# A change to a kernel

A Trainium2 kernel in raw Bass. Each change is traced through the code before it is run; then its result is given, and at the end why.

## The inputs

From the reference program:

~~~python
D_MODEL = 1024
BATCH = 1
SEQ = 128
DEPTH = 1
DEC_BATCH = 1
DEC_SEQ = 512
PAST_LEN = 128
GRID_W = 64
HEAD_DIM = 64
N_Q_HEADS = 8
N_KV_HEADS = 2
GQA_GROUP = N_Q_HEADS // N_KV_HEADS
D_ATTN = N_Q_HEADS * HEAD_DIM
D_KV = N_KV_HEADS * HEAD_DIM
RWKV_HEAD = 64
N_RWKV_HEADS = 8
D_RWKV = N_RWKV_HEADS * RWKV_HEAD
DECAY_LORA = 32
AAA_LORA = 32
GATE_LORA = 96
D_RWKV_IN = 3 * D_RWKV + 2 * DECAY_LORA + 2 * AAA_LORA + GATE_LORA
D_IN = D_ATTN + 2 * D_KV + D_RWKV_IN
D_MIX = D_ATTN + D_RWKV
RWKV_SPLITS = [D_RWKV, 2 * D_RWKV, 3 * D_RWKV, 3 * D_RWKV + 2 * DECAY_LORA, 3 * D_RWKV + 2 * DECAY_LORA + 2 * AAA_LORA]
N_GROUPS = 4
EXPERTS_PER_GROUP = 4
N_EXPERTS = N_GROUPS * EXPERTS_PER_GROUP
TOP_K_FINE = 2
D_EXPERT = 512
Q_BLOCK = 128
ROPE_THETA = 10000.0
NORM_EPS = 1e-6
GN_EPS = 64e-5
DECAY_SCALE = 0.6065306597
kernel_name = 'hymba_gqa_rwkv7_hmoe_diffusion_step'
~~~

The reference program's inputs, by name, type and shape:

~~~text
x_prompt: float32 [1, 128, 1024]
x_sample: float32 [1, 512, 1024]
cache_k: float32 [1, 1, 128, 2, 64]
cache_v: float32 [1, 1, 128, 2, 64]
state_rwkv: float32 [1, 1, 2, 8, 64, 64]
c: float32 [1, 1024]
c_ctx: float32 [1024]
w_mod: float32 [1, 1024, 6144]
b_mod: float32 [1, 6144]
norm1_g: float32 [1, 1024]
norm2_g: float32 [1, 1024]
w_in: float32 [1, 1024, 2528]
mu_shift: float32 [1, 2, 1760]
q_norm_g: float32 [1, 64]
k_norm_g: float32 [1, 64]
w0: float32 [1, 2, 512]
w_lora_up: float32 [1, 2, 32, 512]
a0: float32 [1, 2, 512]
a_lora_up: float32 [1, 2, 32, 512]
g_lora_up: float32 [1, 96, 512]
k_k: float32 [1, 512]
k_a: float32 [1, 512]
r_k: float32 [1, 8, 64]
ln_x_g: float32 [1, 512]
ln_x_b: float32 [1, 512]
w_out: float32 [1, 1024, 1024]
router_c: float32 [1, 1024, 4]
router_c_b: float32 [1, 4]
router_f: float32 [1, 1024, 16]
router_f_b: float32 [1, 16]
exp_gate: float32 [1, 16, 1024, 512]
exp_up: float32 [1, 16, 1024, 512]
exp_down: float32 [1, 16, 512, 1024]
~~~

## The kernel

This version passes the check below. Parts that the changes do not touch are left out, as marked.

~~~python
from contextlib import ExitStack
import numpy as np
import concourse.bass as bass
from concourse import mybir
F32 = mybir.dt.float32
I32 = mybir.dt.int32
ACT = mybir.ActivationFunctionType
ALU = mybir.AluOpType
AX = mybir.AxisListType
P = 128
D = 1024
KT = D // P
T_CTX, T_LAT = 128, 512
T = T_CTX + T_LAT
NTT = T // P
# ... lines 16 to 21 left out
D_RWKV = 512
NC4 = D_RWKV // P
# ... lines 24 to 26 left out
C = 64
NCH = T // C
DS = 0.6065306597
NG, EPG, NE = 4, 4, 16
FE = 512
# ... lines 32 to 37 stand in the diff
SPARE_ROW = NE * T
EPS = 1e-6
GN_EPS = 64e-5
GRID_W = 64
BIG = 3.0e38
_CONST = {}
def _const_cols():
    at = 0
    for name, n in (("ident", P), ("sel", 2 * P), ("istack", C), ("upto", 2 * P), ("blockones", P),
                    ("spare", P), ("eye32", 32), ("eye16", 256),
                    ("rope_c", 4 * HD), ("rope_s", 4 * HD), ("nsel", 40), ("bsel", NTT * P),
                    ("ones", P), ("stricttri", P), ("prio", 4), ("tile_iota", NE), ("expert_row", NE),
                    ("tie", NE), ("rank_of", NE), ("cap_rows", NE), ("out_row", NE), ("gain_rows", 1)):
# ... lines 51 to 61 stand in the diff
    q = np.arange(P)
    half, pos = q // C, q % C
    put("ident", np.eye(P))
    put("istack", pos[:, None] == np.arange(C)[None])
# ... lines 66 to 71 left out
    s, t = pos[:, None], np.arange(C)[None]
    later = np.stack([(t > s), (t < s)], 1).astype(np.float32)
    incl = np.stack([(t >= s), (t <= s)], 1).astype(np.float32)
    cross = (s // 32 != t // 32).astype(np.float32)[:, None]
# ... lines 76 to 81 stand in the diff
    inv = (10000.0 ** (-np.arange(0, hh, 2, dtype=np.float32) / hh)).astype(np.float32)
    tok = np.arange(T_LAT)
    rc = np.zeros((T_LAT, HD), np.float32)
    rs = np.zeros((T_LAT, HD), np.float32)
# ... lines 86 to 108 left out
class Chain:
    def __init__(self, eng, sem):
        self.eng, self.sem, self.n = eng, sem, 0
    def __call__(self, ins):
        self.n += 1
        ins.then_inc(self.sem, 1)
        self.eng.wait_ge(self.sem, self.n)
def build(nc, x_prompt, x_sample, cache_k, cache_v, state_rwkv, c, c_ctx, w_mod, b_mod, norm1_g, norm2_g, w_in,
# ... lines 117 to 120 left out
    with ctx:
        phase_sems = []
        def sem(name):
            one = nc.alloc_semaphore(name)
            phase_sems.append(one)
            return one
        top = [0]
        arena = ctx.enter_context(nc.sbuf_tensor("arena", [P, 53000], F32))
        ps = ctx.enter_context(nc.psum_tensor("ps", [P, 8, 512], F32))
        def view(at, *shape):
            n = int(np.prod(shape))
            assert at + n <= 53000, (at, n)
            v = arena[:, at:at + n]
            if len(shape) == 1:
                return v
            names = "abcdef"[:len(shape)]
            return v.rearrange("p (%s) -> p %s" % (" ".join(names), " ".join(names)), **dict(zip(names, shape)))
# ... lines 138 to 149 left out
        ident, istack, ones, blockones = cst("ident"), cst("istack"), cst("ones"), cst("blockones")
        stricttri = cst("stricttri")
        eye32 = cst("eye32")
        mask_s = view(_CONST["bsel"][0], 2, 2, 2 * C)
# ... lines 154 to 161 left out
        LORA_AT = top[0]
# ... lines 163 to 171 left out
        wsel = take(2, NTT)
        slot_f = take(2, NTT)
        COND_AT = top[0]
        cond32 = take(KT, 35)
        vcache = take(P)
        back_i = ctx.enter_context(nc.sbuf_tensor("back_i", [P, 2 * NTT], I32))
# ... lines 178 to 180 left out
        CB = top[0]
        rws = view(CB, NET, T)
        qk = view(CB + NET * T, NTT, D_ATTN + D_KV)
        vv = view(CB + NET * T + NTT * (D_ATTN + D_KV), NTT, D_KV)
        R = CB + NET * T + NTT * D_QKV
# ... lines 186 to 192 stand in the diff
        xs = view(at, NTT, D); at += NTT * D
        shift1 = view(at, 2, D); gain1 = view(at + 2 * D, 2, D); at += 4 * D
        ring = view(at, 3, KT, 512); at += 3 * KT * 512
        hT = view(at, KT, T); at += KT * T
# ... lines 197 to 204 left out
        z_set, z_done = sem("ztile_set"), nc.alloc_semaphore("zero_done")
        ZERO_BEHIND = {6: range(0, 7), 7: (7,), 8: (8,), 9: (9,), 10: (10,)}
        ZERO_LATE = range(11, NE)
        def zero_region(sp, e, ztile):
            sp.dma_start(xg_d[e * T:(e + 1) * T, :].rearrange("(p b) (h n) -> p (b h) n", p=P, n=512),
                         ztile.unsqueeze(1).to_broadcast([P, 2 * NTT, 512])).then_inc(z_done, 16)
# ... lines 211 to 222 left out
        def chunk_of(what):
            kind, j = what
# ... lines 225 to 251 left out
        at = max(at, MIX_SUMS_END)
# ... lines 253 to 264 left out
        sq = qn
# ... lines 266 to 302 left out
        with nc.Block() as block:
            @block.sync
            def _(sp):
                for n, (what, slot) in enumerate(order1):
                    src, w = chunk_of(what)
                    if held_by[what]:
                        kind, j = held_by[what]
# ... lines 310 to 339 left out
            def _(pool):
                pool.memset(cond32, 0.0).then_inc(cond_zero, 1)
                pool.memset(raw, 0.0).then_inc(raw_zero, 1)
                pool.memset(ztile, 0.0).then_inc(z_set, 1)
                pool.wait_ge(h_ok, 1)
                for dst, src in small:
                    pool.dma_start(dst, src, allow_slow_non_contiguous=True).then_inc(ld_small, 16)
                for z in range(2):
                    pool.dma_start(lora_w[64 * z:64 * z + 32, :], w_lora_up[0, z]).then_inc(ld_small, 16)
                    pool.dma_start(lora_w[64 * z + 32:64 * z + 33, :], w0[0, z].unsqueeze(0)).then_inc(ld_small, 16)
                    for g in range(2):
                        pool.dma_start(lora_a[64 * g + 32 * z:64 * g + 32 * z + 32, :], a_lora_up[0, z]).then_inc(ld_small, 16)
                for g in range(2):
                    for cc in range(2):
                        pool.dma_start(brow2[4 * cc:4 * cc + 4, g, :], b_mod[0, 2048 * (1 + g):2048 * (2 + g)].rearrange(
                            "(j n) -> j n", n=512)).then_inc(ld_brow[g], 16)
                pool.wait_ge(h_ok, NTT)
                pool.memset(g2row[0:8, :], 1.0).then_inc(g2_ones, 1)
                pool.wait_ge(g2_ones, 1)
                for cc in range(2):
                    pool.dma_start(g2row[4 * cc:4 * cc + 2, :], norm2_g[0].rearrange("(j n) -> j n", n=512)).then_inc(ld_g2, 16)
# ... lines 361 to 585 left out
            def _(pe):
# ... lines 587 to 599 left out
                def h_turn(tt):
                    pe.wait_ge(h_ok, tt + 1)
                    if tt >= 2:
                        pe.wait_ge(hT_ok, tt - 1)
                    b = 2 * (tt % 2)
                    for k in range(KT):
                        mm = pe.transpose(ps[:, b + k // 4, (k % 4) * P:(k % 4 + 1) * P], htmp[:, tt % 2, k * P:(k + 1) * P], ident)
                    mm.then_inc(hT_mm, 1)
# ... lines 608 to 701 left out
        at = CHM + 8 * NC4 * T
# ... lines 703 to 708 left out
        zrow = view(53000 - 512, 512)
# ... lines 710 to 791 left out
        EARLY = 11
        first_mm, first_out, ld_mask = sem("first_diag_mm"), sem("first_diag_ok"), sem("ld_mask")
        ROUND = ((0, 1, 2), (3, 4))
        PV = 6
        with nc.Block() as block:
            @block.sync
            def _(sp):
                sp.wait_ge(z_again, 1)
# ... lines 800 to 807 stand in the diff
                for u in range(2):
# ... lines 809 to 815 stand in the diff
                def bonus_sums(c4):
                    pe.wait_ge(rk_ok, c4 + 1)
                    if c4:
# ... lines 819 to 945 left out
            def _(act):
# ... lines 947 to 954 left out
                def key_factors(c4):
                    act.wait_ge(siga_ok, 2 * c4 + 2)
                    for z in range(2):
                        act.activation(part(z, K_, c4), part(z, B_, c4), ACT.Identity, bias=ka1v[:, c4:c4 + 1],
                                       scale=kav[:, c4:c4 + 1]).then_inc(kf_ok, 1)
                def exps(n, p):
# ... lines 961 to 964 left out
                    last = C - 1 if z == 0 else 0
# ... lines 966 to 1138 left out
            def _(pool):
                nc.clear_and_free_semaphores(phase_sems)
# ... lines 1141 to 1224 left out
        with nc.Block() as block:
# ... lines 1226 to 1255 left out
            def _(pool):
                for s in range(STEPS):
                    if s >= 2:
                        pool.wait_ge(y_mm, s - 1)
                    u = UV[s % 2]
                    if s:
                        pool.wait_ge(u_zero, 2 * s)
                    for w in range(2):
                        for jh in range(2):
                            c_ = chunk_at(w ^ jh, s)
                            heads = rows(vt, c_ % 2)[:, c_ // 2].rearrange("q p j n -> q (p j) n")
                            pool.tensor_copy(rows(u, 1 - w)[:, w, jh::2], heads[:, jh::2]).then_inc(ld_v[s % 2], 1)
                            pool.wait_ge(ld_v[s % 2], 4 * (s // 2) + 2 * w + jh + 1)
                    for w in range(2):
                        if s or w:
                            pool.wait_ge(u_zero, 2 * s + w)
                        pool.memset(rows(u, w)[:, w], 0.0).then_inc(u_zero, 1)
                    if s == 0:
                        pool.wait_ge(u_zero, 2)
                        pool.memset(states[0], 0.0).then_inc(zeroed, 1)
                        pool.wait_ge(zeroed, 1)
            @block.tensor
            def _(pe):
# ... lines 1279 to 1289 left out
                def inner(s):
# ... lines 1291 to 1294 left out
                    for p in range(2):
                        for j in range(NC4):
                            h = p * NC4 + j
                            for z in range(2):
                                X = (T1 if z == 0 else T2)[g % 2]
# ... lines 1300 to 1583 left out
        XS = 53000 - NTT * D
        xs2 = view(XS, NTT, D)
        gate2 = view(XS - 2 * D, 2, D)
        RING, PIECE = XS - 2 * D - 9 * KT * FE, KT * FE
# ... lines 1588 to 1591 left out
        wg = [view(RING + j * PIECE, KT, FE) for j in (1, 7, 5)]
        wu = [view(RING + j * PIECE, KT, FE) for j in (2, 3, 6)]
        wd = [view(RING + j * PIECE, 4, D) for j in (8, 4, 0)]
        assert CB + HALF + 4 * D <= RING + PIECE and CB + 2 * HALF <= RING + PIECE and RING + 3 * PIECE <= CHM
        assert CHM + 2 * KT * 512 <= RING + 6 * PIECE and CHM + (NCH + 4) * CHUNK + HALF <= RING + 8 * PIECE
        ld_g, ld_u, ld_d = ([sem(f"{n}_{u}") for u in range(3)] for n in ("ld_gate_w", "ld_up_w", "ld_down_w"))
        ld_xg, y_st = [sem("ld_xg_0"), sem("ld_xg_1")], sem("y_stored")
# ... lines 1599 to 1608 left out
        xg = [view(P, D), view(CB + D, D)]
        SEGS = [[] for _ in range(NR)]
        FIRST_ROUND, LAST_ROUND = [], []
# ... lines 1612 to 1628 left out
        def small_view(*shape):
            v = view(lv[0], *shape)
            lv[0] += int(np.prod(shape))
            assert lv[0] <= LORA_AT + 4 * D_RWKV
            return v
        gmean, gvar = small_view(NCH * NC4), small_view(NCH * NC4)
        logits = small_view(NTT, NG + NE)
        mxc, m2c, gsum, m1f, m2f, e2 = (small_view(NTT) for _ in range(6))
# ... lines 1637 to 1645 left out
        sq, sq2 = small_view(NE, NE), small_view(NE, NE)
        plan_f, over_f = small_view(2, NE), small_view(1 + 2 * NOV)
        back_f, limit_f = small_view(2, NTT), small_view(2, NTT)
# ... lines 1649 to 1661 left out
        with nc.Block() as block:
# ... lines 1663 to 1685 left out
            def _(pool):
                for b, (t0, t1) in enumerate(BATCHES):
                    pool.wait_ge(slot_ok, b + 1)
                    for tt in range(t0, t1):
                        for r in range(2):
                            pool.indirect_dma_start(
                                out=xg_d, out_offset=bass.IndirectOffsetOnAxis(ap=slot_i[:, r * NTT + tt:r * NTT + tt + 1], axis=0),
                                in_=h2[tt], in_offset=None).then_inc(scattered[b], 16)
# ... lines 1694 to 1755 left out
            def _(pe):
# ... lines 1757 to 1802 left out
                def route_logits(tt):
                    cc = 0 if tt == 0 else 1
# ... lines 1805 to 1860 left out
            def _(dve):
# ... lines 1862 to 1893 left out
                def routing_weights():
                    dve.wait_ge(ld_cols, 64)
                    for cc in range(2):
                        ins = dve.tensor_tensor(shift_w[:, cc], router, mod_cols[:, 1, cc].unsqueeze(2).to_broadcast([P, KT, NG + NE]), ALU.mult)
                    ins.then_inc(rw_ok, 1)
                    for cc in range(2):
                        ins = dve.tensor_tensor(route_w[:, cc], router, mod_cols[:, 0, cc].unsqueeze(2).to_broadcast([P, KT, NG + NE]), ALU.mult)
                    ins.then_inc(rw_ok, 1)
                def base_row():
                    dve.wait_ge(base_mm, 1)
                    both = ps[:, 1, 160:160 + 2 * KT * (NG + NE)].rearrange("p (c k n) -> p c n k", c=2, k=KT)
                    for cc in range(2):
                        ins = dve.tensor_reduce(base[:, cc], both[:, cc], AX.X, ALU.add)
                    ch(ins)
                    ch(dve.tensor_tensor(base, base, rbias.unsqueeze(1).to_broadcast([P, 2, NG + NE]), ALU.add))
                def residual(tt, halves=(0, 1)):
                    cc = 0 if tt == 0 else 1
# ... lines 1911 to 1914 left out
                    for half in halves:
                        cols = slice(512 * half, 512 * half + 512)
                        dve.wait_ge(mix_mm, 2 * tt + 1 + half)
                        ch(dve.tensor_tensor(h2[tt][:, cols], ps[:, b + half, :], gate1[:, cc, cols], ALU.mult))
                        ins = dve.tensor_tensor(xs2[:, tt, cols], xs2[:, tt, cols], h2[tt][:, cols], ALU.add)
                        if half or tt == NTT - 1:
                            ins.then_inc(x2_ok if half else x2a_ok, 1)
                def scale_of(tt):
# ... lines 1923 to 1927 left out
                    dve.tensor_scalar(ssq[:, tt:tt + 1], ssq[:, tt:tt + 1], 1.0 / D, EPS, ALU.mult, ALU.add).then_inc(v2_ok, 1)
# ... lines 1929 to 1933 left out
                def normed(tt):
                    cc = 0 if tt == 0 else 1
                    ch(dve.scalar_tensor_tensor(h2[tt], xs2[:, tt, :], rstd[:, tt:tt + 1], gain2[:, cc, :], ALU.mult, ALU.mult))
                    dve.tensor_tensor(h2[tt], h2[tt], shift2[:, cc, :], ALU.add).then_inc(h2_ok, 1)
# ... lines 1938 to 1944 left out
                def choose(b, t0, t1):
                    n, ts = t1 - t0, slice(t0, t1)
                    dve.wait_ge(lg_mm, t1)
                    for tt in range(t0, t1):
                        ins = dve.scalar_tensor_tensor(logits[:, tt], ps[:, (0, 0, 1, 1, 0)[tt], tt * 32:tt * 32 + NG + NE], rstd[:, tt:tt + 1],
# ... lines 1950 to 1961 left out
                    dve.tensor_tensor(e2[:, ts], m2f[:, ts], m1f[:, ts], ALU.subtract).then_inc(d2_ok, 1)
                    for r, hot in ((0, hot1), (1, hot2)):
                        ins = dve.tensor_tensor(E12[:, r, ts].rearrange("p t (g e) -> p t g e", g=NG),
# ... lines 1965 to 1967 left out
                def place_rows(b, t0, t1):
                    n, ts = t1 - t0, slice(t0, t1)
                    dve.wait_ge(rank_mm, b + 1)
                    at, bank = rank_at(b), ps[:, 4 + b % 2]
# ... lines 1972 to 2035 left out
        yo, hid, xgT, sg, hidT = view(CB, D), view(CB + 2 * D, FE), view(P + D, KT, P), view(P + 2 * D, FE), view(LORA_AT + 4 * D_RWKV, 4, P)
        assert CB + 2 * D + FE <= RING and P + 2 * D + FE <= _CONST["prio"][0] and lv[0] <= LORA_AT + 4 * D_RWKV
        (xgT_mm, xgT_ok, g6_mm, u6_mm, sg_ok, hsg_ok, hid_ok, hT6_mm, hT6_ok, y6_mm, yo_a, yo_v) = (sem(n) for n in (
# ... lines 2039 to 2049 stand in the diff
            w = 64 if SEGS[r][0][3] == 2 else 32
            return [(QROWS * c, w, n) for n, c0, _, nq in SEGS[r] for c in range(c0, c0 + nq, w // QROWS)]
        def n_over(eng):
            return eng.value_load(over_i[0:1, 0:1], min_val=0, max_val=NOV)
        with nc.Block() as block:
# ... lines 2055 to 2060 stand in the diff
                sp.dma_start(wd[2], down_of(e)).then_inc(ld_d[2], 16)
                order = sorted((3 * FIRST_ROUND[n] + (0, 1, 5)[k], n, k) for n in range(3, NE) for k in range(3))
                for _, n, k in order:
                    r = LAST_ROUND[n - 3]
                    e = expert_at(sp, n)
                    if k == 0:
                        sp.wait_ge(g6_mm, r + 1)
                        sp.dma_start(wg[n % 3], gate_of(e)).then_inc(ld_g[n % 3], 16)
                    elif k == 1:
                        sp.wait_ge(u6_mm, r + 1)
                        sp.dma_start(wu[n % 3], up_of(e)).then_inc(ld_u[n % 3], 16)
# ... lines 2072 to 2084 stand in the diff
                            sp.wait_ge(o_gm, j + 1)
                            sp.dma_start(wg[OSLOT], gate_of(e)).then_inc(o_gate, 16)
                            sp.wait_ge(o_um, j + 1)
# ... lines 2088 to 2093 stand in the diff
                    pe.wait_ge(ld_xg[r % 2], rows_landed(r))
                    for k in range(KT):
                        mm = pe.transpose(ps[:, XT0 + k // 4, (k % 4) * P:(k % 4 + 1) * P], xg[r % 2][:, k::KT], ident)
                    mm.then_inc(xgT_mm, 1)
                def gate_up(r):
                    pe.wait_ge(xgT_ok, r + 1)
                    for w, b, landed_, done in ((wg, GA, ld_g, g6_mm), (wu, UP, ld_u, u6_mm)):
# ... lines 2101 to 2103 left out
                        for k in range(KT):
                            for c, m, n in tiles_of(r):
                                mm = pe.matmul(ps[c:c + m, b, :], xgT[:, k, c:c + m], w[n % 3][:, k, :], start=(k == 0), stop=(k == KT - 1))
                        mm.then_inc(done, 1)
                def h_turn(r):
                    pe.wait_ge(hid_ok, r + 1)
# ... lines 2110 to 2115 stand in the diff
                            pe.wait_ge(ld_d[n % 3], 16 * (n // 3 + 1))
                    pe.wait_ge(hT6_ok, r + 1)
                    if r:
                        pe.wait_ge(yo_a, r)
                        pe.wait_ge(yo_v, r)
                    for half in range(2):
                        for k in range(4):
                            for c, m, n in tiles_of(r):
                                mm = pe.matmul(ps[c:c + m, Y0 + half, :], hidT[:, k, c:c + m], wd[n % 3][:, k, half * 512:(half + 1) * 512],
                                               start=(k == 0), stop=(k == 3))
                    mm.then_inc(y6_mm, 1)
                x_turn(0)
                gate_up(0)
                x_turn(1)
                h_turn(0)
                for r in range(1, NR):
# ... lines 2132 to 2149 stand in the diff
                            mm.then_inc(o_xt, 1)
                            pe.wait_ge(o_xo, j + 1)
                            pe.wait_ge(o_gate, j * 16 + 16)
                            for k in range(KT):
                                mm = pe.matmul(ps[:, GA, :], xgT[:, k, :], wg[OSLOT][:, k, :], start=(k == 0), stop=(k == KT - 1))
                            mm.then_inc(o_gm, 1)
                            pe.wait_ge(o_up, j * 16 + 16)
                            for k in range(KT):
                                mm = pe.matmul(ps[:, UP, :], xgT[:, k, :], wu[OSLOT][:, k, :], start=(k == 0), stop=(k == KT - 1))
                            mm.then_inc(o_um, 1)
                            pe.wait_ge(o_hid, j + 1)
                            for k in range(4):
                                mm = pe.transpose(ps[:, HT, k * P:(k + 1) * P], hid[:, k::4], ident)
                            mm.then_inc(o_ht, 1)
                            pe.wait_ge(o_ho, j + 1)
                            pe.wait_ge(o_down, j * 16 + 16)
                            for half in range(2):
                                for k in range(4):
# ... lines 2168 to 2173 stand in the diff
                    act.wait_ge(g6_mm, r + 1)
                    act.activation(sg, ps[:, GA, :], ACT.Sigmoid).then_inc(sg_ok, 1)
# ... lines 2176 to 2184 stand in the diff
                        act.wait_ge(y_st, 16 * r)
                    act.activation(yo[:, 0:512], ps[:, Y0, :], ACT.Copy).then_inc(yo_a, 1)
                    act.wait_ge(yo_a, r + 1)
                    act.wait_ge(yo_v, r + 1)
                    act.dma_start(yg_d[r * P:(r + 1) * P, :], yo).then_inc(y_st, 16)
# ... lines 2190 to 2195 left out
                for r in range(1, NR):
                    sigmoid(r)
                    if r + 1 < NR:
# ... lines 2199 to 2211 stand in the diff
                            act.dma_start(xg[0], xg_d[bass.ds(row, P), :]).then_inc(o_rows, 16)
                            act.wait_ge(o_xt, j + 1)
                            act.activation(xgT, ps[:, XT0:XT0 + 2, :].rearrange("p b (k t) -> p (b k) t", t=P), ACT.Copy).then_inc(o_xo, 1)
                            act.wait_ge(o_gm, j + 2)
                            act.activation(sg, ps[:, GA, :], ACT.Sigmoid).then_inc(o_sg, 1)
                            act.wait_ge(o_ht, j + 1)
# ... lines 2218 to 2227 stand in the diff
                ch = Chain(dve, dve6)
                def wide(v, n):
                    return v.unsqueeze(1).to_broadcast([P, n, v.shape[1]])
# ... lines 2231 to 2236 left out
                def overflow_table():
                    iota = cst("tile_iota")
# ... lines 2239 to 2253 left out
                def overflow_rows(hot):
                    iota = cst("tile_iota")
# ... lines 2256 to 2268 left out
                def result_rows():
# ... lines 2270 to 2275 left out
                    ch(dve.tensor_tensor(limit_f, slot_f, limit_f, ALU.is_ge))
                    lookup(back_f, ovsum)
                    ch(dve.tensor_tensor(limit_f, limit_f, back_f, ALU.mult))
# ... lines 2279 to 2285 stand in the diff
                    ch(dve.tensor_scalar(m1f[:, ts], e2[:, ts], 1.0, None, ALU.add))
# ... lines 2287 to 2292 stand in the diff
                    dve.wait_ge(hsg_ok, r + 1)
                    dve.wait_ge(u6_mm, r + 1)
                    dve.tensor_tensor(hid, sg, ps[:, UP, :], ALU.mult).then_inc(hid_ok, 1)
                def y_out(r):
                    dve.wait_ge(y6_mm, r + 1)
                    if r:
                        dve.wait_ge(y_st, 16 * r)
                    dve.tensor_copy(yo[:, 512:], ps[:, Y0 + 1, :]).then_inc(yo_v, 1)
                hidden(0)
                hot = overflow_table()
                for r in range(1, NR):
                    hidden(r)
                    if r == 1:
                        overflow_rows(hot)
# ... lines 2307 to 2314 stand in the diff
                    with dve.Fori(0, NOV) as j:
                        with dve.If(j < more):
                            dve.wait_ge(o_sg, j + 1)
                            dve.tensor_tensor(sg, sg, ps[:, GA, :], ALU.mult).then_inc(o_hs, 1)
                            dve.wait_ge(o_hs, j + 1)
                            dve.wait_ge(o_um, j + 2)
# ... lines 2321 to 2359 stand in the diff
        'exp_gate', 'exp_up', 'exp_down']
_OUTS = [((1, T_CTX, D), 'float32'), ((1, T_LAT, D), 'float32'), ((1, 1, T_CTX, NKV, HD), 'float32'),
         ((1, 1, T_CTX, NKV, HD), 'float32'), ((1, 1, 2, 8, HD, HD), 'float32')]
# ... lines 2363 to 2379 left out
~~~

## The check

Each version is built for the chip and then run in the instruction-level simulator with its race detector on. The run must end, and the outputs must be finite and agree with the reference within bounds. A version can fail by a data race, a semaphore race, a deadlock, NaN or inf, wrong values, a read of memory that it has not written, or a refusal by the build. The simulator fills memory that was never written with NaN and refuses most reads of bytes that still belong to an earlier tile.

## Change 1, to the kernel above

~~~diff
--- before.py
+++ after.py
@@ -32,6 +32,7 @@
 QROWS = 32
 CAPQ = (4, 3, 5, 2, 2, 4, 2, 2, 4, 3, 3, 3, 3, 4, 2, 2)
 FIXED = (1, 0)
+STORED = sum(CAPQ) // 4 - 2
 RANK_OF = (14, 15, 0, 8, 9, 1, 10, 11, 2, 4, 5, 6, 7, 3, 12, 13)
 NR = sum(CAPQ) // 4
 NOV = 12
@@ -51,11 +52,12 @@
         _CONST[name] = (at, n)
         at += n
     _CONST["mask_s"] = (at, 8 * C)
+    _CONST["row_iota"] = (at + 8 * C, P)
     return at
 NCONST = _const_cols()
 EARLY_CONST = 3 * P
 def const_table():
-    out = np.zeros((P, NCONST + 8 * C), np.float32)
+    out = np.zeros((P, NCONST + 8 * C + P), np.float32)
     def put(name, value):
         a, n = _CONST[name]
         out[:, a:a + n] = np.asarray(value, np.float32).reshape(P, n)
@@ -76,6 +78,7 @@
     near = ((s // 32 == t // 32) & (s // 16 != t // 16)).astype(np.float32)[:, None]
     own = (half[:, None, None] == (np.arange(2)[:, None] ^ np.arange(2)[None])[None])[:, :, :, None, None]
     put("mask_s", np.where(own, np.stack([later * (cross - near), incl], 2)[:, :, None], np.stack([later, incl], 2)[:, :, None]))
+    put("row_iota", np.broadcast_to(q, (P, P)))
     put("eye32", (q % 32)[:, None] == np.arange(32)[None])
     put("eye16", np.broadcast_to(np.eye(16).reshape(1, 256), (P, 256)))
     hh = HD // 2
@@ -186,7 +189,7 @@
         attn_d = nc.dram_tensor("attn_scratch", (P, NC4 * T), F32, kind="Internal").ap()
         bonus_d = nc.dram_tensor("bonus_scratch", (P, NC4 * T), F32, kind="Internal").ap()
         xg_d = nc.dram_tensor("gathered_tokens", (SPARE_ROW + P, D), F32, kind="Internal").ap()
-        yg_d = nc.dram_tensor("expert_outputs", ((NR + NOV) * P, D), F32, kind="Internal").ap()
+        yg_d = nc.dram_tensor("expert_outputs", (NR * P, D), F32, kind="Internal").ap()
         mod_d = nc.dram_tensor("mod_scratch", (2, 4 * D), F32, kind="Internal").ap()
         MIX_SUMS_END = R + 4 * T + T + PAST + 8 * NC4 * T + 2 * NTT * D_RWKV + 24 * P + T + 120
         at = R
@@ -800,8 +803,8 @@
                 for e in ZERO_LATE:
                     zero_region(sp, e, zrow)
                 sp.dma_start(xg_d[SPARE_ROW:, :].rearrange("p (h n) -> p h n", n=512), zrow.unsqueeze(1).to_broadcast([P, 2, 512])).then_inc(z_done, 16)
-                sp.dma_start(yg_d[NR * P:, :].rearrange("(p b) (h n) -> p (b h) n", p=P, n=512),
-                             zrow.unsqueeze(1).to_broadcast([P, 2 * NOV, 512])).then_inc(z_done, 16)
+                sp.dma_start(yg_d[STORED * P:, :].rearrange("(p b) (h n) -> p (b h) n", p=P, n=512),
+                             zrow.unsqueeze(1).to_broadcast([P, 4, 512])).then_inc(z_done, 16)
                 sp.wait_ge(z_done, 16 * (NE + 2))
             @block.gpsimd
             def _(pool):
@@ -809,7 +812,7 @@
                     pool.wait_ge(st_row[u], 32)
                 pool.memset(zrow, 0.0).then_inc(z_again, 1)
                 pool.wait_ge(kkb_mm, NC4)
-                pool.dma_start(mask_s.rearrange("p z a n -> p (z a n)"), consts[:, NCONST:]).then_inc(ld_mask, 16)
+                pool.dma_start(mask_s.rearrange("p z a n -> p (z a n)"), consts[:, NCONST:NCONST + 8 * C]).then_inc(ld_mask, 16)
                 pool.wait_ge(ld_mask, 16)
             @block.tensor
             def _(pe):
@@ -2039,11 +2042,46 @@
             "xgT_mm", "xgT_ok", "gate_mm", "up_mm", "sig6_ok", "gsig_ok", "hid_ok", "hidT_mm", "hidT_ok", "down_mm",
             "yo_act", "yo_dve"))
         over_ok, dve6 = sem("over_ok"), sem("dve6")
-        (o_rows, o_gate, o_up, o_down, o_xt, o_xo, o_gm, o_um, o_sg, o_hs, o_hid, o_ht, o_ho, o_ym, o_ya, o_yv, o_st) = (sem(n) for n in (
+        (o_rows, o_gate, o_up, o_down, o_xt, o_xo, o_gm, o_um, o_sg, o_hs, o_hid, o_ht, o_ho, o_ym, o_ya, o_yv) = (sem(n) for n in (
             "o_rows", "o_gate_w", "o_up_w", "o_down_w", "o_turned", "o_turn_ok", "o_gate_mm", "o_up_mm", "o_sig", "o_gsig", "o_hid",
-            "o_hid_mm", "o_hidT", "o_down_mm", "o_y_act", "o_y_dve", "o_stored"))
+            "o_hid_mm", "o_hidT", "o_down_mm", "o_y_act", "o_y_dve"))
         GA, UP, XT0, HT, Y0 = 0, 1, 2, 4, 5
-        OSLOT = NE % 3
+        OSLOT = 2
+        assert LAST_ROUND[NE - 3] == STORED and NE % 3 == 1 and not STORED % 2
+        iota = view(LORA_AT - P, P)
+        early_ok, ld_iota, m7_ok, dg_ok, oh_mm, oh_ok, late_mm, yl_ok, yc_ok, f_mm, y7, st7 = (sem(n) for n in (
+            "early_rows_ok", "ld_iota", "weights_by_row", "diagonals_ok", "weights_turned", "weights_by_slot", "late_down_mm",
+            "late_gated", "late_plain", "final_mm", "y7", "st7"))
+        got = [sem(f"gathered_{tt}") for tt in range(NTT)]
+        o_m, o_mt, o_oh, o_fm, o_acc, o_dv, o_end = (sem(n) for n in (
+            "o_by_row", "o_turned_w", "o_by_slot", "o_final_mm", "o_added", "o_dve", "o_end"))
+        row_parts = [wg[1].rearrange("p k n -> p (k n)")[:, D * i:D * (i + 1)] for i in range(4)]
+        row_parts += [wu[1].rearrange("p k n -> p (k n)")[:, D * i:D * (i + 1)] for i in range(4)]
+        yA, yB = row_parts[0:NTT], row_parts[NTT:] + [xg[1], yo]
+        flat0 = wg[0].rearrange("p k n -> p (k n)")
+        y_gated, y_plain = ([flat0[:, D * (2 * i + a):D * (2 * i + a + 1)] for i in range(2)] for a in range(2))
+        hidT_last = wu[0].rearrange("p k n -> p (k n)")[:, 0:512].rearrange("p (k t) -> p k t", t=P)
+        by_row = [sq.rearrange("p a b -> p (a b)")[:, 0:P], sq.rearrange("p a b -> p (a b)")[:, P:],
+                  sq2.rearrange("p a b -> p (a b)")[:, 0:P], sq2.rearrange("p a b -> p (a b)")[:, P:]]
+        one_choice = view(CB + 2 * D + FE, P)
+        slot_a, slot_b = view(LORA_AT + 5 * D_RWKV, 2, P), xg[0].rearrange("p (c t) -> p c t", t=P)
+        assert CB + 2 * D + FE + P <= RING and KT * (NG + NE) + NG + NE + 2 * NTT + 2 * NC4 * NCH >= 2 * P
+        diag_at = view(COND_AT, 3, P)
+        last_diag = small_view(P)
+        rel = small_view(3, 2, NTT)
+        PLAIN = (0, NTT - 1)
+        DIAG = {(0, 0): diag_at[:, 0], (0, 1): diag_at[:, 1], (NTT - 1, 0): diag_at[:, 2], (NTT - 1, 1): last_diag}
+        ORDER7 = (1, 2, 3, 0, 4)
+        BANKS7 = {1: slice(0, 2), 2: slice(2, 4), 3: slice(5, 7), 0: slice(0, 2), 4: slice(2, 4)}
+        YB = ((Y0, Y0 + 1), (HT, 7))
+        BATCH_IN, BATCHES7 = {3: 0, 9: 1, 10: 2}, ((8, 9), (0, 1, 2, 3), (4, 5, 6, 7))
+        def by_slot(i, tt):
+            n = i * NTT + tt
+            return slot_b[:, n] if n < 8 else slot_a[:, n - 8]
+        o_by_slot, o_by_row = flat0[:, 0:NTT * P].rearrange("p (t s) -> p t s", s=P), flat0[:, D:D + NTT * P].rearrange("p (t s) -> p t s", s=P)
+        o_scaled = flat0[:, 2 * D:3 * D]
+        def halves7(v):
+            return v.rearrange("p (h n) -> p h n", h=2)
         def tiles_of(r):
             if len(SEGS[r]) == 1:
                 return [(0, P, SEGS[r][0][0])]
@@ -2055,6 +2093,7 @@
             @block.sync
             def _(sp):
                 e = expert_at(sp, 2)
+                sp.dma_start(iota, consts[:, NCONST + 8 * C:]).then_inc(ld_iota, 16)
                 sp.dma_start(wg[2], gate_of(e)).then_inc(ld_g[2], 16)
                 sp.dma_start(wu[2], up_of(e)).then_inc(ld_u[2], 16)
                 sp.dma_start(wd[1], exp_down[0, FIXED[1]].rearrange("(p k) n -> p k n", p=P)).then_inc(ld_d[1], 16)
@@ -2072,13 +2111,17 @@
                     else:
                         sp.wait_ge(y6_mm, r + 1)
                         sp.dma_start(wd[n % 3], down_of(e)).then_inc(ld_d[n % 3], 16)
+                def store(tt):
+                    dst = y_prompt[0] if tt == 0 else y_sample[0, (tt - 1) * P:tt * P, :]
+                    sp.dma_start(dst, yA[tt]).then_inc(st7, 16)
+                for n, tt in enumerate(ORDER7):
+                    sp.wait_ge(y7, n + 1)
+                    store(tt)
                 sp.wait_ge(over_ok, 1)
                 more = n_over(sp)
                 with sp.If(more > 0):
-                    held = LAST_ROUND[NE - 3]
-                    sp.wait_ge(g6_mm, held + 1)
-                    sp.wait_ge(u6_mm, held + 1)
-                    sp.wait_ge(y6_mm, held + 1)
+                    sp.wait_ge(late_mm, 4)
+                    sp.wait_ge(st7, 16 * NTT)
                     with sp.Fori(0, NOV) as j:
                         with sp.If(j < more):
                             e = sp.value_load(over_i[0:1, bass.ds(j + 1, 1)], min_val=0, max_val=NE - 1)
@@ -2088,6 +2131,20 @@
                             sp.dma_start(wu[OSLOT], up_of(e)).then_inc(o_up, 16)
                             sp.wait_ge(o_ym, j + 1)
                             sp.dma_start(wd[OSLOT], down_of(e)).then_inc(o_down, 16)
+                    sp.wait_ge(o_end, 1)
+                    for tt in range(NTT):
+                        store(tt)
+                    sp.wait_ge(st7, 32 * NTT)
+                sp.wait_ge(st7, 16 * NTT)
+            @block.gpsimd
+            def _(pool):
+                pool.wait_ge(early_ok, 1)
+                pool.wait_ge(y_st, 16 * STORED)
+                for tt in ORDER7:
+                    for r, dst in enumerate((yA, yB)):
+                        pool.indirect_dma_start(
+                            out=dst[tt], out_offset=None, in_=yg_d,
+                            in_offset=bass.IndirectOffsetOnAxis(ap=back_i[:, r * NTT + tt:r * NTT + tt + 1], axis=0)).then_inc(got[tt], 16)
             @block.tensor
             def _(pe):
                 def x_turn(r):
@@ -2110,6 +2167,31 @@
                     for k in range(4):
                         mm = pe.transpose(ps[:, HT, k * P:(k + 1) * P], hid[:, k::4], ident)
                     mm.then_inc(hT6_mm, 1)
+                def oh_turn(b):
+                    pe.wait_ge(m7_ok, b + 1)
+                    if b:
+                        pe.wait_ge(oh_ok, b)
+                    for a, n in enumerate(BATCHES7[b]):
+                        mm = pe.transpose(ps[:, 7, a * P:(a + 1) * P], by_row[a], ident)
+                    mm.then_inc(oh_mm, 1)
+                def late_half(r, half):
+                    turned_, bank = (hidT, YB[0][half]) if r == STORED else (hidT_last, YB[1][half])
+                    for k in range(4):
+                        for c, m, n in tiles_of(r):
+                            mm = pe.matmul(ps[c:c + m, bank, :], turned_[:, k, c:c + m], wd[n % 3][:, k, half * 512:(half + 1) * 512],
+                                           start=(k == 0), stop=(k == 3))
+                    mm.then_inc(late_mm, 1)
+                def late_rows(tt, i, first, last):
+                    src = (y_plain if tt in PLAIN else y_gated)[i]
+                    for half in range(2):
+                        mm = pe.matmul(ps[:, BANKS7[tt], :][:, half], by_slot(i, tt), src[:, 512 * half:512 * half + 512], start=first, stop=last)
+                    if last:
+                        mm.then_inc(f_mm, 1)
+                def early_rows(tt):
+                    pe.wait_ge(got[tt], 32)
+                    for r, rows_ in enumerate((yA, yB)):
+                        for half in range(2):
+                            pe.matmul(ps[:, BANKS7[tt], :][:, half], DIAG[tt, r], rows_[tt][:, 512 * half:512 * half + 512], start=(r == 0), stop=False)
                 def down(r):
                     for n, _, q0, _ in SEGS[r]:
                         if q0 == 0:
@@ -2132,18 +2214,48 @@
                     gate_up(r)
                     if r + 1 < NR:
                         x_turn(r + 1)
-                    down(r - 1)
-                    h_turn(r)
-                down(NR - 1)
+                    if r <= STORED:
+                        down(r - 1)
+                        h_turn(r)
+                    if r in BATCH_IN:
+                        oh_turn(BATCH_IN[r])
+                pe.wait_ge(ld_d[(NE - 3) % 3], 16 * ((NE - 3) // 3 + 1))
+                pe.wait_ge(hT6_ok, STORED + 1)
+                pe.wait_ge(yo_a, STORED)
+                pe.wait_ge(yo_v, STORED)
+                late_half(STORED, 0)
+                h_turn(NR - 1)
+                late_half(STORED, 1)
+                for n in (NE - 2, NE - 1):
+                    pe.wait_ge(ld_d[n % 3], 16 * (n // 3 + 1))
+                pe.wait_ge(hT6_ok, NR)
+                late_half(NR - 1, 0)
+                late_half(NR - 1, 1)
+                pe.wait_ge(oh_ok, 3)
+                pe.wait_ge(dg_ok, 1)
+                pe.wait_ge(yl_ok, 2)
+                late_rows(1, 0, True, False)
+                late_rows(2, 0, True, False)
+                pe.wait_ge(yc_ok, 2)
+                late_rows(3, 0, True, False)
+                pe.wait_ge(yl_ok, 4)
+                for tt in (1, 2, 3):
+                    late_rows(tt, 1, False, True)
+                pe.wait_ge(yc_ok, 4)
+                for tt in PLAIN:
+                    pe.wait_ge(y7, 2 if tt else 1)
+                    early_rows(tt)
+                    late_rows(tt, 0, False, False)
+                    late_rows(tt, 1, False, True)
                 pe.wait_ge(over_ok, 1)
                 more = n_over(pe)
                 with pe.If(more > 0):
-                    for one in (o_gm, o_um, o_ym):
+                    for one in (o_gm, o_um, o_ym, o_acc):
                         pe.nop().then_inc(one, 1)
-                    pe.wait_ge(yo_a, NR)
-                    pe.wait_ge(yo_v, NR)
+                    pe.wait_ge(y7, NTT)
                     with pe.Fori(0, NOV) as j:
                         with pe.If(j < more):
+                            pe.wait_ge(o_acc, j * NTT + 1)
                             pe.wait_ge(o_rows, j * 16 + 16)
                             for k in range(KT):
                                 mm = pe.transpose(ps[:, XT0 + k // 4, (k % 4) * P:(k % 4 + 1) * P], xg[0][:, k::KT], ident)
@@ -2168,6 +2280,20 @@
                                     mm = pe.matmul(ps[:, Y0 + half, :], hidT[:, k, :], wd[OSLOT][:, k, half * 512:(half + 1) * 512],
                                                    start=(k == 0), stop=(k == 3))
                             mm.then_inc(o_ym, 1)
+                            pe.wait_ge(o_m, j + 1)
+                            for tt in range(NTT):
+                                mm = pe.transpose(ps[:, XT0 + tt // 4, (tt % 4) * P:(tt % 4 + 1) * P], o_by_row[:, tt], ident)
+                            mm.then_inc(o_mt, 1)
+                            pe.wait_ge(o_oh, j + 1)
+                            pe.wait_ge(o_ya, j + 1)
+                            pe.wait_ge(o_yv, j + 1)
+                            for tt in range(NTT):
+                                if tt >= 2:
+                                    pe.wait_ge(o_acc, j * NTT + tt)
+                                for half in range(2):
+                                    mm = pe.matmul(ps[:, (GA, Y0)[tt % 2] + half, :], o_by_slot[:, tt], yo[:, 512 * half:512 * half + 512],
+                                                   start=True, stop=True)
+                                mm.then_inc(o_fm, 1)
             @block.scalar
             def _(act):
                 def sigmoid(r):
@@ -2176,9 +2302,17 @@
                 def x_out(r):
                     act.wait_ge(xgT_mm, r + 1)
                     act.activation(xgT, ps[:, XT0:XT0 + 2, :].rearrange("p b (k t) -> p (b k) t", t=P), ACT.Copy).then_inc(xgT_ok, 1)
+                def oh_out(b):
+                    act.wait_ge(oh_mm, b + 1)
+                    dst = (slot_a, slot_b[:, 0:4], slot_b[:, 4:8])[b]
+                    act.activation(dst, ps[:, 7, 0:P * len(BATCHES7[b])].rearrange("p (c t) -> p c t", t=P), ACT.Copy).then_inc(oh_ok, 1)
+                def y_late(i):
+                    for half in range(2):
+                        act.wait_ge(late_mm, 2 * i + half + 1)
+                        act.activation(y_plain[i][:, 512 * half:512 * half + 512], ps[:, YB[i][half], :], ACT.Copy).then_inc(yc_ok, 1)
                 def h_out(r):
                     act.wait_ge(hT6_mm, r + 1)
-                    act.activation(hidT, ps[:, HT, :].rearrange("p (k t) -> p k t", t=P), ACT.Copy).then_inc(hT6_ok, 1)
+                    act.activation(hidT if r < NR - 1 else hidT_last, ps[:, HT, :].rearrange("p (k t) -> p k t", t=P), ACT.Copy).then_inc(hT6_ok, 1)
                 def y_out(r):
                     act.wait_ge(y6_mm, r + 1)
                     if r:
@@ -2199,13 +2333,17 @@
                         x_out(r + 1)
                     if r + 3 < NR:
                         load_rows(act, r + 3)
-                    y_out(r - 1)
+                    if r <= STORED:
+                        y_out(r - 1)
                     h_out(r)
-                y_out(NR - 1)
-                act.wait_ge(y_st, 16 * NR)
+                    if r in BATCH_IN:
+                        oh_out(BATCH_IN[r])
+                y_late(0)
+                y_late(1)
                 act.wait_ge(over_ok, 1)
                 more = n_over(act)
                 with act.If(more > 0):
+                    act.wait_ge(y7, NTT)
                     with act.Fori(0, NOV) as j:
                         with act.If(j < more):
                             row = act.value_load(over_i[0:1, bass.ds(j + 1 + NOV, 1)], min_val=0, max_val=SPARE_ROW)
@@ -2218,10 +2356,9 @@
                             act.activation(hidT, ps[:, HT, :].rearrange("p (k t) -> p k t", t=P), ACT.Copy).then_inc(o_ho, 1)
                             act.wait_ge(o_ym, j + 2)
                             act.activation(yo[:, 0:512], ps[:, Y0, :], ACT.Copy).then_inc(o_ya, 1)
-                            act.wait_ge(o_ya, j + 1)
-                            act.wait_ge(o_yv, j + 1)
-                            act.dma_start(yg_d[bass.ds(j * P + NR * P, P), :], yo).then_inc(o_st, 16)
-                            act.wait_ge(o_st, j * 16 + 16)
+                            act.wait_ge(o_mt, j + 1)
+                            act.activation(o_by_slot, ps[:, XT0:XT0 + 2, :].rearrange("p b (c t) -> p (b c) t", t=P)[:, 0:NTT], ACT.Copy).then_inc(o_oh, 1)
+                            act.wait_ge(o_acc, j * NTT + NTT + 1)
                             act.activation(sg[:, 0:1], sg[:, 0:1], ACT.Copy)
             @block.vector
             def _(dve):
@@ -2279,7 +2416,10 @@
                     lookup(back_f, outE)
                     ch(dve.tensor_tensor(back_f, back_f, limit_f, ALU.add))
                     ch(dve.tensor_tensor(back_f, back_f, slot_f, ALU.add))
-                    ch(dve.tensor_copy(back_i[:, :], back_f.rearrange("p r t -> p (r t)")))
+                    ch(dve.tensor_scalar(limit_f, back_f, float(NR * P - 1), None, ALU.min))
+                    dve.tensor_copy(back_i[:, :], limit_f.rearrange("p r t -> p (r t)")).then_inc(early_ok, 1)
+                    for i in range(3):
+                        ch(dve.tensor_scalar(rel[:, i], back_f, -float((STORED + i) * P), None, ALU.add))
                 def weigh(t0, t1):
                     ts = slice(t0, t1)
                     ch(dve.tensor_reduce(gsum[:, ts], expc[:, ts], AX.X, ALU.add))
@@ -2287,6 +2427,39 @@
                     ch(dve.tensor_tensor(m1f[:, ts], m1f[:, ts], gsum[:, ts], ALU.mult))
                     ch(dve.reciprocal(wsel[:, 0, ts], m1f[:, ts]))
                     ch(dve.tensor_tensor(wsel[:, 1, ts], wsel[:, 0, ts], e2[:, ts], ALU.mult))
+                def weight_of(step, to, i, tt):
+                    step(dve.scalar_tensor_tensor(to, iota, rel[:, i, 0, tt:tt + 1], wsel[:, 0, tt:tt + 1].to_broadcast([P, P]), ALU.is_equal, ALU.mult))
+                    step(dve.scalar_tensor_tensor(one_choice, iota, rel[:, i, 1, tt:tt + 1], wsel[:, 1, tt:tt + 1].to_broadcast([P, P]), ALU.is_equal, ALU.mult))
+                    return dve.tensor_tensor(to, to, one_choice, ALU.add)
+                def weights_by_row(b):
+                    dve.wait_ge(ld_iota, 16)
+                    if b:
+                        dve.wait_ge(oh_mm, b)
+                    for a, n in enumerate(BATCHES7[b]):
+                        ch(weight_of(ch, by_row[a], n // NTT, n % NTT))
+                    dve.tensor_copy(one_choice[:, 0:1], by_row[0][:, 0:1]).then_inc(m7_ok, 1)
+                def diagonals():
+                    for (tt, r), to in DIAG.items():
+                        ch(dve.tensor_scalar(to, ident, wsel[:, r, tt:tt + 1], None, ALU.mult))
+                    dve.tensor_copy(one_choice[:, 0:1], ident[:, 0:1]).then_inc(dg_ok, 1)
+                def gated(i):
+                    for half in range(2):
+                        cols = slice(512 * half, 512 * half + 512)
+                        dve.wait_ge(yc_ok, 2 * i + half + 1)
+                        dve.tensor_tensor(y_gated[i][:, cols], y_plain[i][:, cols], gate2[:, 1, cols], ALU.mult).then_inc(yl_ok, 1)
+                def early_sum(tt):
+                    dve.wait_ge(got[tt], 32)
+                    ch(dve.scalar_tensor_tensor(yA[tt], yB[tt], e2[:, tt:tt + 1], yA[tt], ALU.mult, ALU.add))
+                    ch(dve.scalar_tensor_tensor(yA[tt], yA[tt], wsel[:, 0, tt:tt + 1], gate2[:, 1], ALU.mult, ALU.mult))
+                    ch(dve.tensor_tensor(yA[tt], yA[tt], xs2[:, tt, :], ALU.add))
+                def final(n, tt):
+                    dve.wait_ge(f_mm, n + 1)
+                    both_ = ps[:, BANKS7[tt], :]
+                    if tt in PLAIN:
+                        ch(dve.tensor_tensor(halves7(yA[tt]), halves7(gate2[:, 0 if tt == 0 else 1]), both_, ALU.mult))
+                        dve.tensor_tensor(yA[tt], yA[tt], xs2[:, tt, :], ALU.add).then_inc(y7, 1)
+                    else:
+                        dve.tensor_tensor(halves7(yA[tt]), halves7(yA[tt]), both_, ALU.add).then_inc(y7, 1)
                 def hidden(r):
                     dve.wait_ge(sg_ok, r + 1)
                     dve.tensor_tensor(sg, sg, ps[:, GA, :], ALU.mult).then_inc(hsg_ok, 1)
@@ -2307,8 +2480,19 @@
                     if r == 2:
                         result_rows()
                         weigh(0, NTT)
-                    y_out(r - 1)
-                y_out(NR - 1)
+                    if r == 4:
+                        diagonals()
+                    if r in BATCH_IN:
+                        weights_by_row(BATCH_IN[r])
+                    if r <= STORED:
+                        y_out(r - 1)
+                early_sum(1)
+                early_sum(2)
+                gated(0)
+                early_sum(3)
+                gated(1)
+                for n, tt in enumerate(ORDER7):
+                    final(n, tt)
                 dve.wait_ge(over_ok, 1)
                 more = n_over(dve)
                 with dve.If(more > 0):
@@ -2321,39 +2505,22 @@
                             dve.tensor_tensor(hid, sg, ps[:, UP, :], ALU.mult).then_inc(o_hid, 1)
                             dve.wait_ge(o_ym, j + 2)
                             dve.tensor_copy(yo[:, 512:], ps[:, Y0 + 1, :]).then_inc(o_yv, 1)
-        yA, yB = view(CB, NTT, D), view(CB + NTT * D, NTT, D)
-        got, y7, st7, dve7 = [sem(f"gathered_{tt}") for tt in range(NTT)], sem("y7"), sem("st7"), sem("dve7")
-        first7 = sem("first7")
-        with nc.Block() as block:
-            @block.gpsimd
-            def _(pool):
-                for tt in range(NTT):
-                    for r, dst in enumerate((yA, yB)):
-                        pool.indirect_dma_start(
-                            out=dst[:, tt, :], out_offset=None, in_=yg_d,
-                            in_offset=bass.IndirectOffsetOnAxis(ap=back_i[:, r * NTT + tt:r * NTT + tt + 1], axis=0)).then_inc(got[tt], 16)
-            @block.vector
-            def _(dve):
-                ch = Chain(dve, dve7)
-                for tt in range(NTT):
-                    cc = 0 if tt == 0 else 1
-                    dve.wait_ge(got[tt], 32)
-                    dve.wait_ge(first7, tt + 1)
-                    ch(dve.scalar_tensor_tensor(yA[:, tt, :], yB[:, tt, :], wsel[:, 1, tt:tt + 1], yA[:, tt, :], ALU.mult, ALU.add))
-                    ch(dve.tensor_tensor(yA[:, tt, :], yA[:, tt, :], gate2[:, cc, :], ALU.mult))
-                    dve.tensor_tensor(yA[:, tt, :], yA[:, tt, :], xs2[:, tt, :], ALU.add).then_inc(y7, 1)
-            @block.scalar
-            def _(act):
-                for tt in range(NTT):
-                    act.wait_ge(got[tt], 32)
-                    act.activation(yA[:, tt, :], yA[:, tt, :], ACT.Copy, scale=wsel[:, 0, tt:tt + 1]).then_inc(first7, 1)
-            @block.sync
-            def _(sp):
-                for tt in range(NTT):
-                    sp.wait_ge(y7, tt + 1)
-                    dst = y_prompt[0] if tt == 0 else y_sample[0, (tt - 1) * P:tt * P, :]
-                    sp.dma_start(dst, yA[:, tt, :]).then_inc(st7, 16)
-                sp.wait_ge(st7, 16 * NTT)
+                            done = [0]
+                            def step(ins):
+                                done[0] += 1
+                                ins.then_inc(o_dv, 1)
+                                dve.wait_ge(o_dv, j * (4 * NTT + 1) + done[0])
+                            for tt in range(NTT):
+                                step(weight_of(step, o_by_row[:, tt], 2, tt))
+                            step(dve.tensor_scalar(rel[:, 2], rel[:, 2], -float(P), None, ALU.add))
+                            dve.tensor_copy(one_choice[:, 0:1], o_by_row[:, 0, 0:1]).then_inc(o_m, 1)
+                            for tt in range(NTT):
+                                cc = 0 if tt == 0 else 1
+                                dve.wait_ge(o_acc, j * NTT + tt + 1)
+                                dve.wait_ge(o_fm, j * NTT + tt + 1)
+                                step(dve.tensor_tensor(halves7(o_scaled), halves7(gate2[:, cc]), ps[:, (GA, Y0)[tt % 2]:(GA, Y0)[tt % 2] + 2, :], ALU.mult))
+                                dve.tensor_tensor(yA[tt], yA[tt], o_scaled, ALU.add).then_inc(o_acc, 1)
+                    dve.tensor_copy(one_choice[:, 0:1], ident[:, 0:1]).then_inc(o_end, 1)
 _INS = ['x_prompt', 'x_sample', 'cache_k', 'cache_v', 'state_rwkv', 'c', 'c_ctx', 'w_mod', 'b_mod', 'norm1_g',
         'norm2_g', 'w_in', 'mu_shift', 'q_norm_g', 'k_norm_g', 'w0', 'w_lora_up', 'a0', 'a_lora_up', 'g_lora_up',
         'k_k', 'k_a', 'r_k', 'ln_x_g', 'ln_x_b', 'w_out', 'router_c', 'router_c_b', 'router_f', 'router_f_b',
~~~

### Trace

1. Hunks in order:
   - `STORED` = NR-2.
   - A DRAM constant `row_iota` after the mask, with the mask DMA now bounded.
   - `yg_d` shrinks to NR*P rows, and its zero fill starts at STORED*P.
   - New semaphores and views: row_parts, flat0, hidT_last, by_row, slot_a/b, diag_at, rel. `OSLOT` becomes 2.
   - SP loads iota, stores the outputs, and stores again after overflow.
   - Pool gathers early.
   - PE gets `oh_turn`, `late_half`, `late_rows`, `early_rows`. ACT gets `oh_out`, `y_late`.
   - DVE gets weights, diagonals, `gated`, `early_sum`, `final`.
   - The overflow loop accumulates in place, and the last block is removed.

2. Numbers. CAPQ sums to 48, so NR=12 and STORED=10. Running sums are 4,7,12,14,16,20,22,24,28,31,34,37,40,44,46,48. With ranks laid out in sequence, expert 12 ends in round 9, expert 13 fills round 10, and 14 and 15 share round 11. That agrees with `assert LAST_ROUND[NE - 3] == STORED`.

3. Does SP still receive enough `y6_mm`? `down` now runs for rounds 0 to 9, giving 10. The largest request is n=15, r=LAST_ROUND[12]=9, which asks for 10. Enough. The `ld_d` waits formerly inside `down` reappear: n=13 waits 16*5 on ld_d[1]; 14 and 15 have their own.

4. Zero rows. `yg_d[STORED*P:]` is 256 rows; with p=128, b=2 and h=2 the view is [128,4,512], matching the broadcast. Gather indices are clamped to 1535, a zero row. Rows 0 to 1279 are written by y_out(0..9). Entries in rounds 10 and 11 or in overflow therefore gather zeros.

5. Are the gather destinations free? yA and yB cover wg[1], wu[1] (4096 each, four 1024 rows), xg[1] and yo. Pool waits `y_st` at 160. The tenth store follows y_out(9), which needs `y6_mm` 10, and PE issues down(9) after gate_up(10) and x_turn(11). Thus wg[1], wu[1] (expert 13) and xg[1] (round 11) have been read, and yo's store has landed. back_i is covered by `early_ok`.

6. PE tail banks. late_half(10,·) writes 5 and 6 after `yo_a` 10 and `yo_v` 10. h_turn(11) rewrites bank 4 after `hT6_ok` 11, so h_out(10) has finished. late_half(11) uses banks 4 and 7 after `hT6_ok` 12. Could oh_out(2) still be reading bank 7? ACT issues it at r=10, before h_out(11); the Trainium skill's page on PSUM calls the ScalarE queue strict FIFO, so increment 12 comes from an instruction behind it. hidT_last keeps hidT intact for late_half(10,1), and wu[0] is free because h_turn(11) follows gate_up(11).

7. Batches. (8,9) goes at r=3, (0..3) at 9, (4..7) at 10. DVE weights_by_row(1) waits `oh_mm` 1, and batch 2 waits 2; PE waits `m7_ok` b+1 and `oh_ok` b. At r=9 PE stops for m7_ok 2 after down(8) and h_turn(9), while DVE needs only hidden(9) and oh_mm 1, so no cycle forms. slot_b overlays xg[0]; x_turn(10) precedes oh_turn(1) on PE, and no round 12 is loaded. `by_slot` sends n=8,9 to slot_a, matching the `dst` tuple in oh_out. by_row reuses sq and sq2 after result_rows at r=2.

8. Last-stage banks. Rows 1, 2, 3 use banks 0-1, 2-3, 5-6. hidden(11) is ordered by `hid_ok` 12, x_out(11) by `xgT_ok` 12, and y_late(0) by `yc_ok` 2. Rows 0 and 4 reuse 0-1 and 2-3 after `y7` 1 and 2, which are the finals of tt=1 and 2 in ORDER7. Each bank has a single open group: `start=True` occurs once, in late_rows(·,0) for 1, 2, 3 and in early_rows with r==0 for the plain ones. The has_written rule in the Trainium skill's page on PSUM is therefore respected.

9. Do the tail waits form a cycle? ACT h_out(11) needs hT6_mm 12, which PE issues after late_half(10,0), needing only round-10 results. DVE gated(0) follows early_sum(2), whose gathers need only y_st 160. PE needs yl_ok 2, then yc_ok 2, yl_ok 4, yc_ok 4. Finals follow f_mm 1 to 5. SP's weight loads precede its y7 waits and do not depend on them. All advance.

10. flat0 is wg[0], expert 15. y_late(0) waits late_mm 1, which is behind gate_up(11) on PE; its four 1024 parts fill 4096. y_gated is ordered through yc_ok.

11. Values. Middle tiles: (yB*e2+yA)*w0*gate + xs, plus late rows gated and weighted. weigh sets wsel1 = wsel0*e2, so the sum agrees. Tiles 0 and 4 sum diag*rows and by_slot*y_plain, then apply gate2 index 0 or 1 and add xs2. by_row is [token, slot]; its transpose is [slot, token], the correct stationary operand. rel subtracts (10+i)*128. Unused slots hold zeroed or real tokens, finite.

12. Operand rules. The weights take [P,1] pointer scalars and one broadcast; where `final` reads PSUM, it takes one PSUM input and one SBUF input; PE outputs are at most 512 fp32, each within one bank. Nothing illegal appears.

13. Overflow path, if taken. `o_acc` starts at 1 by PE nop; DVE waits at least 1 before its first increment, so the two writers are ordered. Steps per trip: 5*3+1+5=21, equal to `4*NTT+1`. PE waits o_acc j*5+tt for tt>=2, so bank pairs 0-1 and 5-6 have been read. The in-place yA adds follow o_fm, hence o_gate, which SP issues only after st7 80. Final stores wait o_end, then st7 160.

14. Places. diag_at needs 384 of 408 columns (280+128). slot_a begins where hidT ends (5*512), and the asserted 270 covers 256, though the layout there is left out. `iota` at LORA_AT-128 overlays bytes allocated in left-out lines, and its DMA lands at the start of the block; whether a late user remains is not printed. small_view is asserted. The consts DRAM shape declaration is not shown. The removed block's got waits reappear in early_sum and early_rows; its st7 wait stands at SP's end.

15. No fault follows from the printed lines. The riskiest new access is the gather into weight slots and yo while round 11 still runs; `pool.wait_ge(y_st, 16 * STORED)` closes it. The remaining doubt is the iota placement. The forecast is a pass.

Verdict before the run: it passes the check (chance of passing: 77 in 100).

### Result

The version passed the check. It also gave the right result on a Trainium2 chip.

## Why change 1 passed

A near version failed with a data race:

~~~text
PsumBankConflict: PSUM bank conflict (core 0): DVE READ(ps) and the earlier Activation READ(ps) both use PSUM bank 5, partitions 0-31, and nothing orders them: the earlier instruction is Activation instruction #471 and engine DVE is only synchronized with Activation instructions through #469.
Prior Instruction I-8997 : ACT Activation wait:S[late_down_mm]>=1 out=[dt.float32@arena_set+14088:[[53000, 128], [1, 512]]] in=[dt.float32@ps_set+2560:[[4096, 128], [1, 512]], 0, 1, 0] func=ActivationFunctionType.Copy  update:S[late_plain]++1
[cut]
~~~

From that version to this one (the hunks that bear on the fault; 13 others are left out):

~~~diff
--- before.py
+++ after.py
@@ -2073,6 +2073,6 @@
         DIAG = {(0, 0): diag_at[:, 0], (0, 1): diag_at[:, 1], (NTT - 1, 0): diag_at[:, 2], (NTT - 1, 1): last_diag}
         ORDER7 = (1, 2, 3, 0, 4)
-        BANKS7 = {1: slice(0, 2), 2: slice(4, 8, 3), 3: slice(5, 7), 0: slice(2, 4), 4: slice(0, 2)}
-        YB = (Y0, XT0)
+        BANKS7 = {1: slice(0, 2), 2: slice(2, 4), 3: slice(5, 7), 0: slice(0, 2), 4: slice(2, 4)}
+        YB = ((Y0, Y0 + 1), (HT, 7))
         BATCH_IN, BATCHES7 = {3: 0, 9: 1, 10: 2}, ((8, 9), (0, 1, 2, 3), (4, 5, 6, 7))
         def by_slot(i, tt):
@@ -2311,5 +2310,5 @@
                     for half in range(2):
                         act.wait_ge(late_mm, 2 * i + half + 1)
-                        act.activation(y_plain[i][:, 512 * half:512 * half + 512], ps[:, YB[i] + half, :], ACT.Copy).then_inc(yc_ok, 1)
+                        act.activation(y_plain[i][:, 512 * half:512 * half + 512], ps[:, YB[i][half], :], ACT.Copy).then_inc(yc_ok, 1)
                 def h_out(r):
                     act.wait_ge(hT6_mm, r + 1)
@@ -2449,6 +2446,6 @@
                     for half in range(2):
                         cols = slice(512 * half, 512 * half + 512)
-                        dve.wait_ge(late_mm, 2 * i + half + 1)
-                        dve.tensor_tensor(y_gated[i][:, cols], gate2[:, 1, cols], ps[:, YB[i] + half, :], ALU.mult).then_inc(yl_ok, 1)
+                        dve.wait_ge(yc_ok, 2 * i + half + 1)
+                        dve.tensor_tensor(y_gated[i][:, cols], y_plain[i][:, cols], gate2[:, 1, cols], ALU.mult).then_inc(yl_ok, 1)
                 def early_sum(tt):
                     dve.wait_ge(got[tt], 32)
~~~

The easiest break is the first late half-row in PSUM bank 5, because two engines need it: ACT copies it to SBUF (`y_late`) and DVE gates it (`gated`).

In this version `gated` does not read that bank at all; DVE reads bank 5 only later, as in `final` for tile 3, behind `f_mm`. `dve.wait_ge(yc_ok, 2 * i + half + 1)` waits for the ACT copy, and the product reads `y_plain[i][:, cols]` from SBUF. PE next writes bank 5 in `late_rows(3, 0, True, False)`, behind `pe.wait_ge(yc_ok, 2)`.

The near version waited `late_mm` in both engines and `gated` read `ps[:, YB[i] + half, :]`. The message shows I-8997 waiting for `late_down_mm` to reach 1 and reading from offset 2560, which is 5*512 or bank 5. It names the DVE side only as a read of `ps`, so the pair is likely `gated(0)`, half 0. One matmul increment released both, and nothing ordered them to each other.

The deciding rule is from the Trainium skill's page on PSUM: two engines may not access one bank and quadrant at once, ScalarE read against VectorE read included. The message states the same.

The trace in hindsight. The forecast was right. Step 10 comes nearest to the deciding line, with "y_gated is ordered through yc_ok", and step 8 gives the PE wait `yc_ok` 2. Neither weighs an ACT read against a DVE read of one bank, and step 15 named the gather as riskiest. The recount holds: 12 rounds, 10 `down` calls, 384 of 408 columns, 270 against 256, 21 overflow steps. Step 2's round layout and step 14's `iota`, `slot_a` and `consts` rest on left-out lines. The pass settles that doubt for the tested inputs. Whether the run took the overflow path of step 13 is not shown.

To carry over. When a change lets ACT and DVE both consume one matmul result, check that the two reads of the PSUM bank, where they share a quadrant, are ordered to each other and not just each to the matmul, or that one engine takes an SBUF copy after a wait on it.
